# A change to a kernel

A Trainium2 kernel in raw Bass for eight cores. Each change is traced through the code before it is run; then its result is given, and at the end why.

## The inputs

From the reference program:

~~~python
D_MODEL = 2048
BATCH = 8
SEQ = 2048
DEPTH = 4
CHUNK = 64
QBLK = 128
EPS = 1e-6
A_HEADS = 8
A_NOPE = 128
A_ROPE = 64
A_VDIM = 128
A_QLORA = 512
A_KVLORA = 256
ROPE_THETA = 10000.0
B_HEADS = 8
B_HDIM = 128
B_PREV = 8
B_BAND = (B_PREV + 1) * CHUNK
REL_CLIP = 128
SG_WIDTH = D_MODEL
SG_GROUPS = 8
SG_LEN = 128
A_WIDTH = A_HEADS * A_VDIM
B_WIDTH = B_HEADS * B_HDIM
AB_WIDTH = A_WIDTH + B_WIDTH
AB_IN = A_QLORA + A_KVLORA + A_ROPE + 3 * B_WIDTH + AB_WIDTH
N_EVEN = (DEPTH + 1) // 2
N_ODD = DEPTH // 2
kernel_name = "hybrid_mla_bandattn_gmlp_sandwich_adaln"
def setup_inputs(seed: int = 0) -> dict:
    key = jax.random.key(seed)
    ks = jax.random.split(key, 20)
    f32 = jnp.float32
    nrm = lambda k, shp, s: jax.random.normal(k, shp, f32) * s
    return {
        "x": nrm(ks[0], (BATCH, SEQ, D_MODEL), 1.0),
        "c": nrm(ks[1], (BATCH, D_MODEL), 1.0),
        "w_mod": nrm(ks[2], (DEPTH, D_MODEL, 3 * D_MODEL), 0.5 * D_MODEL ** -0.5),
        "b_mod": nrm(ks[3], (DEPTH, 3 * D_MODEL), 0.01),
        "g_pre": 1.0 + nrm(ks[4], (DEPTH, D_MODEL), 0.05),
        "g_post": 1.0 + nrm(ks[5], (DEPTH, D_MODEL), 0.05),
        "ab_w_in": nrm(ks[6], (N_EVEN, D_MODEL, AB_IN), D_MODEL ** -0.5),
        "a_g_q": 1.0 + nrm(ks[7], (N_EVEN, A_QLORA), 0.05),
        "a_w_uq": nrm(ks[8], (N_EVEN, A_QLORA, A_HEADS * (A_NOPE + A_ROPE)), A_QLORA ** -0.5),
        "a_g_kv": 1.0 + nrm(ks[9], (N_EVEN, A_KVLORA), 0.05),
        "a_w_ukv": nrm(ks[10], (N_EVEN, A_KVLORA, A_HEADS * (A_NOPE + A_VDIM)), A_KVLORA ** -0.5),
        "b_rel_bias": nrm(ks[11], (N_EVEN, B_HEADS, 2 * REL_CLIP + 1), 0.5),
        "ab_w_out": nrm(ks[12], (N_EVEN, AB_WIDTH, D_MODEL), AB_WIDTH ** -0.5),
        "sg_w_in": nrm(ks[13], (N_ODD, D_MODEL, 3 * SG_WIDTH), D_MODEL ** -0.5),
        "sg_ln_g": 1.0 + nrm(ks[14], (N_ODD, SG_WIDTH), 0.05),
        "sg_ln_b": nrm(ks[15], (N_ODD, SG_WIDTH), 0.01),
        "sg_w_s": nrm(ks[16], (N_ODD, SG_GROUPS, SG_LEN, SG_LEN), 0.5 * SG_LEN ** -0.5),
        "sg_b_s": 1.0 + nrm(ks[17], (N_ODD, SG_GROUPS, SG_LEN), 0.05),
        "sg_w_out": nrm(ks[18], (N_ODD, SG_WIDTH, D_MODEL), SG_WIDTH ** -0.5),
    }
~~~

## The kernel

This version passes the check below. Parts that the changes do not touch are left out, as marked.

~~~python
import numpy as np
from contextlib import ExitStack
import concourse.bass as bass
import concourse.mybir as mybir
from concourse.bass_utils import run_bass_kernel_spmd
F32 = mybir.dt.float32
BF16 = mybir.dt.bfloat16
AF = mybir.ActivationFunctionType
ALU = mybir.AluOpType
AX = mybir.AxisListType
S = 2048
D = 2048
DEPTH = 4
EPS = 1e-6
NEG = -30000.0
CE = ("pe", "act", "dve", "pool")
class Tok:
    __slots__ = ("name", "w", "r", "closed", "pr", "psum", "at", "hold")
    ALL = []
    def __init__(self, name, psum=False):
        self.name = name
        self.psum = psum
        self.reset()
        Tok.ALL.append(self)
    def reset(self):
        self.w = {}
        self.r = {}
        self.pr = {}
        self.closed = False
        self.at = 0
        self.hold = 0
# ... lines 32 to 35 left out
class Prog:
# ... lines 37 to 76 left out
    def op(self, eng, fn, r=(), w=(), wp=(), sig=True, dma=False, wl=False):
# ... lines 78 to 111 left out
        for t in wp:
            _merge(waits, t.r)
            if not t.closed:
                _merge(waits, t.pr)
        if eng == "pe":
            waits.pop("pe", None)
        elif xs:
# ... lines 119 to 130 left out
            else:
                waits.pop(eng, None)
# ... lines 133 to 142 left out
        else:
            pr, pw, pwp = self.pend[eng]
# ... lines 145 to 159 left out
        self.stream[eng].append((waits, fn, inc))
        if self.hook is not None and not wl and not self.pend["pe"][0]:
            self.hook()
    def emit(self, eng, e):
        seen = {}
        for waits, fn, inc in self.stream[eng]:
            for k, v in waits.items():
                if seen.get(k, 0) >= v:
                    continue
                seen[k] = v
                e.wait_ge(self.semh(k), v)
            if fn is not None:
                ins = fn(e)
                if inc is not None:
# ... lines 174 to 176 left out
def build(depth=DEPTH, stop=None):
    Tok.ALL = []
    nc = bass.Bass("TRN2", target_bir_lowering=False)
    def din(name, shape, dt=F32):
        return nc.dram_tensor(name, list(shape), dt, kind="ExternalInput").ap()
    def dscr(name, shape, dt):
        return nc.dram_tensor(name, list(shape), dt).ap()
    x_in = din("x", [S, D])
    ccol = din("ccol", [128, 16])
    w_mod = din("w_mod", [4, D, 6144])
    b_mod = din("b_mod", [4, 6144])
# ... lines 188 to 196 stand in the diff
    crep = din("crep", [128, 16])
    ab_w_out = din("ab_w_out", [2, D, D])
    sg_w_in = din("sg_w_in", [2, D, 6144])
    lng_col = din("lng_col", [128, 32])
    lnb_col = din("lnb_col", [128, 32])
    sg_w_s = din("sg_w_s", [2, 8, 128, 128])
# ... lines 203 to 209 stand in the diff
    QN = dscr("QN", [8, 128, S], BF16)
    QR = dscr("QR", [4, 128, S], BF16)
    KN = dscr("KN", [8, 128, S], BF16)
    VA = dscr("VA", [S, 1024], BF16)
    BQ = dscr("BQ", [8, 128, S], BF16)
    BK = dscr("BK", [8, 128, S], BF16)
    BV = dscr("BV", [S, 1024], BF16)
    GT = dscr("GT", [S, D], BF16)
    UG = dscr("UG", [16, 128, S], BF16)
    VR = dscr("VR", [S, D], F32)
    es = ExitStack()
    with es:
        def sb(name, shape, dt):
            return es.enter_context(nc.sbuf_tensor(name, list(shape), dt))
        A = sb("A", [128, 16 * 2048], BF16)
        A3 = A[:].rearrange("p (k t) -> p k t", t=2048)
        AR = sb("AR", [128, 142 * 512], BF16)
        WB = [AR[:, 8192 * i:8192 * (i + 1)] for i in range(4)]
        SL = [AR[:, 32768 + 4096 * i:32768 + 4096 * (i + 1)] for i in range(8)]
        HB = [AR[:, 65536 + 2048 * i:65536 + 2048 * (i + 1)] for i in range(2)]
        row = AR[0:1, 69632:70656].bitcast(F32)
        brow = AR[0:1, 70656:71680].bitcast(F32)
        grow = AR[0:1, 71680:72704].bitcast(F32)
        PS = es.enter_context(nc.psum_tensor("PS", [128, 4096], F32))
        identb = sb("identb", [128, 128], BF16)
        onesb = sb("onesb", [128, 128], BF16)
# ... lines 236 to 248 stand in the diff
        H_t = [Tok("H%d" % i) for i in range(16)]
        HB_t = [Tok("HB%d" % i) for i in range(2)]
        PS_t = [Tok("PS%d" % i, psum=True) for i in range(8)]
        c_t = Tok("consts")
        st_t = [Tok("st%d" % i) for i in range(5)]
        row_t = Tok("row")
        brow_t = Tok("brow")
        grow_t = Tok("grow")
        M_t = [Tok("M%d" % i) for i in range(12)]
        X_t = {id(XS[0]): [Tok("XA%d" % i) for i in range(16)], id(XS[1]): [Tok("XB%d" % i) for i in range(16)],
               id(out): [Tok("out%d" % i) for i in range(16)], id(x_in): [Tok("xin%d" % i) for i in range(16)]}
        QN_t = [Tok("QN%d" % i) for i in range(8)]
        QR_t = [Tok("QR%d" % i) for i in range(4)]
        KN_t = [Tok("KN%d" % i) for i in range(8)]
        VA_t = Tok("VA")
        BQ_t = [Tok("BQ%d" % i) for i in range(8)]
        BK_t = [Tok("BK%d" % i) for i in range(8)]
        BV_t = Tok("BV")
        GT_t = [Tok("GT%d" % i) for i in range(4)]
        UG_t = [Tok("UG%d" % i) for i in range(16)]
        VR_t = [Tok("VR%d" % i) for i in range(16)]
        def H(i):
            return SL[i // 2][:, (i % 2) * 2048:(i % 2) * 2048 + 2048]
        def H32(i):
            return H(i).bitcast(F32)
        def Fs(j):
            return SL[j].bitcast(F32)
        def F_t(j):
            return [H_t[2 * j], H_t[2 * j + 1]]
        def bank(b):
            return PS[:, b * 512:(b + 1) * 512]
        def Ag(k, g):
            return A_t[k][4 * g:4 * g + 4]
        def mm(o, lhsT, rhs, start, stop, r, w, sig):
            P.op("pe", lambda e: e.matmul(o, lhsT, rhs, start=start, stop=stop), r=r, w=w, sig=sig)
        def act(o, i, func, r, w=(), wp=(), bias=None, scale=None, accum=None):
            kw = {}
            if bias is not None:
                kw["bias"] = bias
            if scale is not None:
                kw["scale"] = scale
            if accum is not None:
                kw["accum_out"] = accum
            P.op("act", lambda e: e.activation(out=o, in_=i, func=func, **kw), r=r, w=w, wp=wp)
        def ts(eng, o, i, s1, s2, op0, op1, r, w=(), wp=()):
            if s2 is None:
                P.op(eng, lambda e: e.tensor_scalar(o, i, s1, None, op0), r=r, w=w, wp=wp)
            else:
                P.op(eng, lambda e: e.tensor_scalar(o, i, s1, s2, op0, op1), r=r, w=w, wp=wp)
        def stt(eng, o, i0, sc, i1, op0, op1, r, w=(), wp=()):
            P.op(eng, lambda e: e.scalar_tensor_tensor(o, i0, sc, i1, op0, op1), r=r, w=w, wp=wp)
        def tt(eng, o, i0, i1, op, r, w=(), wp=()):
            P.op(eng, lambda e: e.tensor_tensor(o, i0, i1, op), r=r, w=w, wp=wp)
        def cp(eng, o, i, r, w=(), wp=()):
            P.op(eng, lambda e: e.tensor_copy(o, i), r=r, w=w, wp=wp)
        def recip(o, i, r, w=(), wp=()):
            P.op("dve", lambda e: e.reciprocal(o, i), r=r, w=w, wp=wp)
        def mset(eng, o, val, w=(), wp=()):
            P.op(eng, lambda e: e.memset(o, val), w=w, wp=wp)
        def dma(q, o, i, r=(), w=(), wp=(), slow=False):
            if slow:
                P.op(q, lambda e: e.dma_start(out=o, in_=i, allow_slow_non_contiguous=True), r=r, w=w, wp=wp, dma=True)
            else:
                P.op(q, lambda e: e.dma_start(out=o, in_=i), r=r, w=w, wp=wp, dma=True)
        def chk(name):
            if stop == name:
                raise _Stop()
        rr = {"bank": 0, "fm": 0, "w": 0, "st": 0, "b6": 0, "mod": 0}
        def nb():
            b = rr["bank"] % 8
            rr["bank"] += 1
            return b
        def nfm():
            b = 4 * (rr["fm"] % 2)
            rr["fm"] += 1
            return b
        plan = {"bufs": [], "fns": [], "ready": [], "k": 0, "issued": 0}
        WBUF = {"W%d" % i: (WB[i], [WB_t[i]]) for i in range(4)}
# ... lines 327 to 335 left out
        def wload_generic(buf, issue_fn):
            k = plan["k"]
            plan["k"] += 1
            if P.hook is None:
                plan["fns"].append(issue_fn)
                plan["ready"].append(max(t.at for t in WBUF[buf][1]))
                issue_fn()
            elif plan["issued"] <= k:
                wpump(k)
        def ring():
            rr["w"] += 1
            return "W%d" % ((rr["w"] - 1) % 4)
        def wload(src, nkc, ncols, bufcols=None, col_off=0, buf=None):
            bufcols = bufcols or ncols
            buf = buf or ring()
            ap, toks = WBUF[buf]
            view = ap[:, 0:nkc * bufcols].rearrange("p (k c) -> p k c", c=bufcols)
            def issue():
                P.op("pool", lambda e: e.dma_start(out=view[:, :, col_off:col_off + ncols], in_=src.rearrange("(k p) c -> p k c", p=128)),
                     w=toks, dma=True, wl=True)
            wload_generic(buf, issue)
            return view, toks
        def consts():
            dma("pool", identb[:], ident_d[:, :], w=[c_t])
# ... lines 360 to 371 stand in the diff
                return
            l, cg = mod_seq[n]
            c0 = (cg % 4) * 512
            dma("sp", brow, b_mod[l:l + 1, cg * 512:(cg + 1) * 512], w=[brow_t])
            if cg // 4 == 1:
                dma("sp", grow, g_pre[l:l + 1, c0:c0 + 512], w=[grow_t])
            elif cg // 4 == 2:
                dma("sp", grow, g_post[l:l + 1, c0:c0 + 512], w=[grow_t])
        def mod_group(l, cg, b=None):
# ... lines 381 to 385 left out
            wv, wt = wload(w_mod[l, :, cg * 512:(cg + 1) * 512], 16, 512)
            kind = cg // 4
            c0 = (cg % 4) * 512
            if b is None:
                b = nb()
            for kc in range(16):
                mm(bank(b)[0:1, :], csT[:, kc:kc + 1], wv[:, kc, :], kc == 0, kc == 15, r=wt + [c_t], w=[PS_t[b]], sig=(kc == 15))
            tt("dve", row, bank(b)[0:1, :], brow, ALU.add, r=[PS_t[b], brow_t], w=[row_t])
# ... lines 394 to 400 left out
        tail = []
# ... lines 402 to 409 left out
        def tick():
            keep = []
            for n, fn in tail:
                if n <= 1:
                    fn()
                else:
                    keep.append((n - 1, fn))
            tail[:] = keep
        def b6():
            rr["b6"] += 1
            return (rr["b6"] - 1) % 6
# ... lines 421 to 426 left out
        def norm_stages(l_out, l_next, Xprev, Xnext):
            AR_, BR_ = 6, 7
            cols = {}
# ... lines 430 to 435 left out
            def newst(t_):
                si = rr["st"] % 5
                rr["st"] += 1
                cols[t_] = (si, si * 12)
# ... lines 440 to 448 left out
            def s2(t_):
                si, c = cols[t_]
                s_ = [st_t[si]]
                y, x = Fs(ys(t_)), Fs(xs(t_))
                h, ht = HB[t_ % 2], HB_t[t_ % 2]
                act(h, x, AF.Square, r=F_t(xs(t_)), w=s_ + [ht], accum=st[:, c + 7:c + 8])
                act(st[:, c + 8:c + 9], st[:, c + 7:c + 8], AF.Sqrt, r=s_, w=s_, bias=EPS, scale=1.0 / D)
                recip(st[:, c + 9:c + 10], st[:, c + 8:c + 9], r=s_, w=s_)
                stt("dve", y, x, st[:, c + 9:c + 10], Fs(AR_), ALU.mult, ALU.mult, r=F_t(xs(t_)) + F_t(AR_) + s_, w=F_t(ys(t_)))
                tt("pool", h, y, Fs(BR_), ALU.add, r=F_t(ys(t_)) + F_t(BR_), w=[ht])
                ht.hold += 1
            def s3(t_):
                h, ht = HB[t_ % 2], HB_t[t_ % 2]
                ht.hold -= 1
                for q in range(2):
                    b = 6 + q
                    tp = bank(b).bitcast(BF16)
                    for j in range(8):
                        fc = 8 * q + j
                        o, i_ = tp[:, j * 128:(j + 1) * 128], h[:, fc * 128:(fc + 1) * 128]
                        P.op("pe", lambda e, o=o, i_=i_: e.transpose(o, i_, identb[:]), r=[ht, c_t], w=[PS_t[b]], sig=(j == 7))
                    dst = A3[:, 8 * q:8 * q + 8, t_ * 128:(t_ + 1) * 128]
                    src = tp.rearrange("p (c t) -> p c t", t=128)
                    act(dst, src, AF.Copy, r=[PS_t[b]], w=[A_t[8 * q + j][t_] for j in range(8)])
            def hold2(t_):
                return F_t(xs(t_)) + F_t(ys(t_)) + F_t(AR_) + F_t(BR_)
            return load, newst, s1, s2, s3, cols, hold2
        def norm0():
            rep_load(6, 1)
            rep_load(7, 0)
# ... lines 479 to 492 stand in the diff
            for cg in range(4):
                ws.append(wload(w_out_l[:, cg * 512:(cg + 1) * 512], 16, 512, buf=bufs[cg]))
            rep_load(0, l * 3 + 2)
            load(0)
            def more():
                load(1)
                if make_h:
                    rep_load(6, l * 3 + 4)
                    rep_load(7, l * 3 + 3)
            if not tail:
# ... lines 503 to 508 left out
            for u, (t_, cg) in enumerate(units):
                wv, wt = ws[cg]
                if cg == 0:
                    newst(t_)
                b = b6()
                for kc in range(16):
                    mm(bank(b), A3[:, kc, t_ * 128:(t_ + 1) * 128], wv[:, kc, :], kc == 0, kc == 15,
# ... lines 516 to 520 left out
                act(bank(b), bank(b), AF.Square, r=[PS_t[b]], w=[st_t[si]] if cg == 0 else [], wp=[] if cg == 0 else [st_t[si]],
                    accum=st[:, c + cg:c + cg + 1])
# ... lines 523 to 538 left out
        def fm_unit(wv, wt, cols, nkc, rhs_fn, b, tg, M=128):
            for kc in range(nkc):
                rhs, rt = rhs_fn(kc, tg)
                mm(bank(b)[0:M, :], wv[:, kc, cols], rhs, kc == 0, kc == nkc - 1, r=wt + rt, w=[PS_t[b]], sig=(kc == nkc - 1))
            tick()
        def fm_block(wv, wt, cols, nkc, rhs_fn, b0, M=128, banks=None):
            for kc in range(nkc):
                for tg in range(4):
                    rhs, rt = rhs_fn(kc, tg)
                    b = b0 + tg
                    mm(bank(b)[0:M, :], wv[:, kc, cols], rhs, kc == 0, kc == nkc - 1, r=wt + rt, w=[PS_t[b]], sig=(kc == nkc - 1))
        def rhs_A(kc, tg):
            return A3[:, kc, tg * 512:(tg + 1) * 512], Ag(kc, tg)
        def tm_tile(t_, rhs_fn, nkc, lhs_fn):
            b = nb()
            for kc in range(nkc):
                lhsT, lt = lhs_fn(kc, t_)
                rhs, rt = rhs_fn(kc)
                mm(bank(b), lhsT, rhs, kc == 0, kc == nkc - 1, r=lt + rt, w=[PS_t[b]], sig=(kc == nkc - 1))
            return b
        def lhs_A(kc, t_):
            return A3[:, kc, t_ * 128:(t_ + 1) * 128], [A_t[kc][t_]]
        ev = {"i": 0}
        def evac_copy(o, i_, r, w=(), wp=()):
            ev["i"] += 1
            if ev["i"] % 2 == 0:
# ... lines 565 to 638 stand in the diff
                b0 = nfm()
                fm_block(wkv, wkt, slice(h * 256, h * 256 + 128), 2, rhs_ckv, b0)
                hi = eh[ek % 4]
                ek += 1
                for tg in range(4):
# ... lines 644 to 698 stand in the diff
                return H(12 + k // 4)[:, 512 * (k % 4):512 * (k % 4) + 512 * n], PTA_t[k:k + n]
            def slab(c0):
                if len(mods) > 12:
                    mods.pop(0)()
                return wload(w_in[:, c0:c0 + 512], 16, 512)
            def fm_cols(c0, dst, dst_t):
                for blk in range(8):
                    if blk % 4 == 0:
                        wv_, wt_ = slab(c0 + blk * 128)
                    b0 = nfm()
                    fm_block(wv_, wt_, slice((blk % 4) * 128, (blk % 4) * 128 + 128), 16, rhs_A, b0)
                    o, ot = stage(4 * (blk % 2), 4)
                    for tg in range(4):
                        evac_copy(o[:, tg * 512:(tg + 1) * 512], bank(b0 + tg), r=[PS_t[b0 + tg]], w=[ot[tg]])
                    dma("sp", dst[blk], o, r=ot, w=[dst_t[blk]])
            def tm_cols(c0, fn, dst, dst_t):
                wv_, wt_ = slab(c0)
                for t_ in range(16):
                    b = tm_tile(t_, lambda kc: (wv_[:, kc, :], wt_), 16, lhs_A)
                    o, ot = stage(t_ % 8, 1)
                    fn(o, bank(b), r=[PS_t[b]], w=ot)
                    dma("sp", dst[t_ * 128:(t_ + 1) * 128, :], o, r=ot, wp=[dst_t])
            fm_cols(832, BQ, BQ_t)
            early(0)
            fm_cols(1856, BK, BK_t)
            for cg in range(2):
                tm_cols(2880 + cg * 512, evac_copy, BV[:, cg * 512:(cg + 1) * 512], BV_t)
            early(1)
            for cg in (0, 2, 1, 3):
                tm_cols(3904 + cg * 512, lambda o, i_, r, w: act(o, i_, AF.Silu, r=r, w=w), GT[:, cg * 512:(cg + 1) * 512], GT_t[cg])
                if cg == 2:
                    early(2)
            while len(mods) > 12:
                mods.pop(0)()
# ... lines 733 to 739 stand in the diff
                ch.w = dict(parent.w)
                ch.r = dict(parent.r)
                ch.pr = dict(parent.pr)
                ch.closed = parent.closed
        def tok_join(parent, children):
            w, r, pr = {}, {}, {}
            for ch in children:
                _merge(w, ch.w)
                _merge(r, ch.r)
                _merge(r, ch.w)
                _merge(pr, ch.pr)
            parent.w, parent.r, parent.pr, parent.closed = w, r, pr, True
        SS_t = [Tok("SS%d" % k) for k in range(16)]
        KV_t = [Tok("KV%d" % k) for k in range(8)]
        PTA_t = [Tok("PTA%d" % k) for k in range(8)]
        PTB_t = [Tok("PTB%d" % k) for k in range(4)]
        TP_t = [Tok("TP%d" % k) for k in range(4)]
# ... lines 757 to 781 left out
        def attn(i, KRz):
# ... lines 783 to 816 left out
            TP = [H(14)[:, k * 256:(k + 1) * 256] for k in range(4)]
            bt = [H32(15)[:, k * 256:(k + 1) * 256] for k in range(2)]
            scl = {"a": 192.0 ** -0.5, "b": 128.0 ** -0.5}
            def kv(kind, n):
                k = 2 * (n % 2) + (kind == "b")
                lo, mid, hi = kvr[k]
# ... lines 823 to 868 left out
            def run(mods):
# ... lines 870 to 900 left out
                def s_stage(x):
# ... lines 902 to 905 left out
                    kind, n, G, first, last, tl, masks, bias = it
# ... lines 907 to 946 left out
                def pv_stage(x):
# ... lines 948 to 950 left out
                    kind, n, G, first, last, tl, masks, bias = it
# ... lines 952 to 963 left out
                def evict(x, kind, n, G, ob):
# ... lines 965 to 978 left out
                    def trans():
                        tb_ = take_o()
                        tp = bank(tb_).bitcast(BF16)
                        for q in range(2):
                            o, i_ = tp[:, q * 128:(q + 1) * 128], TP[ti][:, q * 128:(q + 1) * 128]
# ... lines 984 to 1014 left out
        def odd_layer(i):
            w_in = sg_w_in[i]
# ... lines 1017 to 1056 left out
            for cg in range(4):
                wu, wut = wload(w_in[:, cg * 512:(cg + 1) * 512], 16, 512, buf=Wn(2 * (cg % 2)))
                wg, wgt = wload(w_in[:, 4096 + cg * 512:4096 + (cg + 1) * 512], 16, 512, buf=Wn(2 * (cg % 2) + 1))
                for cb in range(4):
                    fc = cg * 4 + cb
                    cs_ = slice(cb * 128, (cb + 1) * 128)
# ... lines 1063 to 1133 left out
            for t_ in range(16):
                c = (t_ % 4) * 32
                s_ = [BN_t[t_ % 4]]
                for cg in range(4):
                    u += 1
                    wv, wt = vs[cg]
# ... lines 1140 to 1146 left out
                    if cg == 3:
                        P.op("dve", lambda e, o=bn[:, c + 24:c + 26], i_=bn[:, c:c + 24]: e.bn_aggr(o, i_), r=s_, w=s_)
                        act(bn[:, c + 26:c + 27], bn[:, c + 25:c + 26], AF.Sqrt, r=s_, w=s_, bias=EPS, scale=1.0)
                        recip(bn[:, c + 27:c + 28], bn[:, c + 26:c + 27], r=s_, w=s_)
                        stt("dve", bn[:, c + 28:c + 29], bn[:, c + 24:c + 25], -1.0, bn[:, c + 27:c + 28], ALU.mult, ALU.mult, r=s_, w=s_)
                        vn = H(14 + t_ % 2)
                        for k_ in range(4):
                            act(vn[:, k_ * 512:(k_ + 1) * 512], bank(held[k_]), AF.Identity, r=[PS_t[held[k_]]] + s_, wp=[H_t[14 + t_ % 2]],
                                bias=bn[:, c + 28:c + 29], scale=bn[:, c + 27:c + 28])
                        for q in range(4):
                            tasks.setdefault(u + 1 + q, []).append(later([H_t[10], H_t[12 + t_ % 2], H_t[14 + t_ % 2]] + F_t(4), lambda t_=t_, q=q: spatial(t_, q)))
                    for fn in tasks.pop(u, []):
                        fn()
            for u_ in sorted(tasks):
                for fn in tasks[u_]:
                    tail.append((u_ - u, fn))
            tail.append((max(tasks) - u, lambda: (tok_join(H_t[11], TM_t), tok_join(row_t, BN_t + [LN_t]))))
            return [Wn(2), Wn(3), Wn(0), Wn(1)]
        TM_t = [Tok("TM%d" % k) for k in range(2)]
        LN_t = Tok("LN")
        def whole():
            consts()
            chk("const")
# ... lines 1170 to 1177 stand in the diff
                if l == 0:
                    mods = [(lambda b=None, cg=cg: mod_group(0, cg, b)) for cg in range(8, 12)]
                    mods += [(lambda b=None, l1=l1, cg=cg: mod_group(l1, cg, b)) for l1 in (1, 2) for cg in range(12)]
                elif l == 2:
# ... lines 1182 to 1188 stand in the diff
                    w_out_l = ab_w_out[i]
                else:
                    bufs = odd_layer(i)
                    w_out_l = sg_w_out[i]
                chk("mix%d" % l)
                Xnext = out if l + 1 == depth else XS[(l + 1) % 2]
                out_norm(l, w_out_l, Xcur, Xnext, l + 1 < depth, bufs)
                chk("out%d" % l)
                Xcur = Xnext
            tail_flush()
        def reset_all():
            P.reset()
            for t in Tok.ALL:
# ... lines 1202 to 1207 left out
            tail[:] = []
# ... lines 1209 to 1216 left out
        fin = {}
# ... lines 1218 to 1220 left out
        with nc.Block() as block:
# ... lines 1222 to 1234 left out
            def _(e):
                P.emit("sp", e)
        build.stats = {e: len(s) for e, s in P.stream.items()}
    return nc
def _host_inputs(inputs, b):
    f = np.float32
    x = np.ascontiguousarray(inputs["x"][b], dtype=f)
    c = np.asarray(inputs["c"][b], dtype=f)
    def col(v):
        return np.ascontiguousarray(np.asarray(v, dtype=f).reshape(-1, 128).T)
    def cols(m):
        return np.ascontiguousarray(np.concatenate([col(m[l]) for l in range(m.shape[0])], axis=1))
    tab = np.asarray(inputs["b_rel_bias"], dtype=f)
    kk = np.arange(64)[:, None]
    cc = np.arange(320)[None, :]
    idx = np.minimum(cc - kk + 128, 256)
    TB = tab[:, :, idx]
    tb4 = np.full((2, 8, 128, 256), NEG, dtype=f)
    tb4[:, :, 0:64, :] = TB[:, :, :, 0:256]
    tb4[:, :, 64:128, 64:256] = TB[:, :, :, 0:192]
    tb3 = np.empty((2, 8, 128, 128), dtype=f)
    tb3[:, :, 0:64, :] = TB[:, :, :, 128:256]
    tb3[:, :, 64:128, :] = TB[:, :, :, 64:192]
    crep = np.ascontiguousarray(np.broadcast_to(tab[:, :, 256].reshape(1, 16), (128, 16)), dtype=f)
# ... lines 1259 to 1271 stand in the diff
        "ident": np.eye(128, dtype=f), "ropecs": cs,
    }
    return {k: np.ascontiguousarray(np.asarray(v, dtype=f)) for k, v in d.items()}
_NC = {}
def kernel(**inputs):
    inputs = {k: np.asarray(v) for k, v in inputs.items()}
    if DEPTH not in _NC:
        _NC[DEPTH] = build(DEPTH)
    nc = _NC[DEPTH]
    shared = None
    in_maps = []
    for b in range(8):
        m = _host_inputs(inputs, b) if shared is None else dict(shared)
        if shared is None:
            shared = m
        else:
            m["x"] = np.ascontiguousarray(inputs["x"][b], dtype=np.float32)
            m["ccol"] = np.ascontiguousarray(np.asarray(inputs["c"][b], dtype=np.float32).reshape(-1, 128).T)
        in_maps.append(m)
    res = run_bass_kernel_spmd(nc, in_maps, core_ids=list(range(8)))
    return np.stack([np.asarray(r["out"]) for r in res.results], axis=0).astype(np.float32)
~~~

## The check

Each version is built for the chip and then run in the instruction-level simulator with its race detector on. The run must end, and the outputs must be finite and agree with the reference within bounds. A version can fail by a data race, a semaphore race, a deadlock, NaN or inf, wrong values, a read of memory that it has not written, or a refusal by the build. The simulator fills memory that was never written with NaN and refuses most reads of bytes that still belong to an earlier tile. The race detector takes semaphore waits and drains, with what follows from them, as order. Queue order serves between TensorE's matmuls and transposes, except in the row-tile case below; on another engine it does not order a compute instruction's write after an earlier compute instruction's read, whatever the distance. It also counts as data races, when nothing orders them, two engines on one PSUM bank and 32-partition quadrant, reads included; two matmuls from different row tiles of one tiling mode into one bank and quadrant; and two Pool instructions in which different Q7 cores both read or both write the same 16 partitions, the cores being counted from each operand's start partition. A wait on an engine's compute instruction covers its earlier compute instructions. Most reads of SBUF or PSUM bytes last written under another tensor's name are refused, padding included.

## Change 1, to the kernel above

~~~diff
--- before.py
+++ after.py
@@ -188,9 +188,9 @@
     g_pre = din("g_pre", [4, D])
     g_post = din("g_post", [4, D])
     ab_w_in = din("ab_w_in", [2, D, 5952])
-    gq_col = din("gq_col", [128, 8])
+    a_g_q = din("a_g_q", [2, 512])
     a_w_uq = din("a_w_uq", [2, 512, 1536])
-    gkv_col = din("gkv_col", [128, 4])
+    a_g_kv = din("a_g_kv", [2, 256])
     a_w_ukv = din("a_w_ukv", [2, 256, 2048])
     tb4 = din("tb4", [2, 8, 128, 256])
     tb3 = din("tb3", [2, 8, 128, 128])
@@ -203,7 +203,7 @@
     sg_b_s = din("sg_b_s", [2, 1024])
     sg_w_out = din("sg_w_out", [2, D, D])
     ident_d = din("ident", [128, 128])
-    ropecs = din("ropecs", [128, S])
+    ropecs = din("ropecs", [128, 1024])
     out = nc.dram_tensor("out", [S, D], F32, kind="ExternalOutput").ap()
     XS = [dscr("XA", [S, D], F32), dscr("XB", [S, D], F32)]
     MROW = dscr("MROW", [12, D], F32)
@@ -236,13 +236,10 @@
         onesf = sb("onesf", [128, 128], F32)
         csT = sb("csT", [128, 16], BF16)
         ccol_t = AR[:, 71680:71712].bitcast(F32)
-        gq_t = sb("gq_t", [128, 8], F32)
-        gkv_t = sb("gkv_t", [128, 4], F32)
         crep_t = sb("crep_t", [128, 16], F32)
         lng_t = AR[:, 69632 + 256:69632 + 288].bitcast(F32)
         lnb_t = AR[:, 69632 + 288:69632 + 320].bitcast(F32)
         st = sb("st", [128, 60], F32)
-        fold3 = sb("fold3", [128, 192], BF16)
         P = Prog(nc, es)
         A_t = [[Tok("A%d_%d" % (k, t)) for t in range(16)] for k in range(16)]
         WB_t = [Tok("WB%d" % i) for i in range(4)]
@@ -360,12 +357,8 @@
             mset("dve", onesb[:], 1.0, wp=[c_t])
             mset("dve", onesf[:], 1.0, wp=[c_t])
             dma("sp", ccol_t, ccol[:, :], w=[grow_t])
-            dma("sp", gq_t[:], gq_col[:, :], wp=[c_t])
-            dma("sp", gkv_t[:], gkv_col[:, :], wp=[c_t])
             dma("sp", crep_t[:], crep[:, :], wp=[c_t])
             act(csT[:], ccol_t, AF.Silu, r=[grow_t], wp=[c_t])
-            mset("dve", fold3[:], 0.0, w=[c_t])
-            tt("dve", fold3[:, 64:128], identb[:, 0:64], identb[:, 64:128], ALU.add, r=[c_t], w=[c_t])
         mod_seq = [(0, cg) for cg in (4, 5, 6, 7, 0, 1, 2, 3, 8, 9, 10, 11)] + [(l, cg) for l in (1, 2, 3) for cg in range(12)]
         def mod_pre(n):
             if n >= len(mod_seq):
@@ -479,14 +472,15 @@
             load, newst, s1, s2, s3, cols, hold2 = norm_stages(None, 0, x_in, None)
             load(0)
             load(1)
-            for t_ in range(16):
-                newst(t_)
-                s2(t_)
+            def step(t_):
+                if 2 <= t_ <= 17:
+                    s3(t_ - 2)
+                if t_ < 16:
+                    newst(t_)
+                    s2(t_)
                 if t_ + 2 < 16:
                     load(t_ + 2)
-                if t_ >= 1:
-                    s3(t_ - 1)
-            tail.append((0, lambda: s3(15)))
+            return step
         def out_norm(l, w_out_l, Xprev, Xnext, make_h, bufs):
             load, newst, s1, s2, s3, cols, hold2 = norm_stages(l, l + 1, Xprev, Xnext)
             ws = []
@@ -565,74 +559,101 @@
                 act(o, i_, AF.Copy, r=r, w=w, wp=wp)
             else:
                 cp("dve", o, i_, r=r, w=w, wp=wp)
-        def even_layer(i, mods):
+        LRN_t = [Tok("LR%d" % k) for k in range(6)]
+        RT_t = [Tok("RT%d" % i) for i in range(4)]
+        def rope_tm(src, srct, ngr, t_, ta, tb, dst, rtok, wtok):
+            cs_ = H32(0)[:, t_ * 64:t_ * 64 + 64]
+            c_b = cs_[:, 0:32].unsqueeze(1).to_broadcast([128, 2 * ngr, 32])
+            s_b = cs_[:, 32:64].unsqueeze(1).to_broadcast([128, 2 * ngr, 32])
+            v3 = src.rearrange("p (g c) -> p g c", c=32)
+            tt("dve", ta.rearrange("p (g c) -> p g c", c=32), v3, c_b, ALU.mult, r=srct + [H_t[0]], w=[rtok])
+            tt("dve", tb.rearrange("p (g c) -> p g c", c=32), v3, s_b, ALU.mult, r=srct + [H_t[0]], wp=[rtok])
+            ta4, tb4_, d4 = [z.rearrange("p (g h c) -> p g h c", h=2, c=32) for z in (ta, tb, dst)]
+            tt("dve", d4[:, :, 0, :], ta4[:, :, 0, :], tb4_[:, :, 1, :], ALU.subtract, r=[rtok], w=[wtok])
+            tt("dve", d4[:, :, 1, :], ta4[:, :, 1, :], tb4_[:, :, 0, :], ALU.add, r=[rtok], wp=[wtok])
+        def even_layer(i, mods, pre):
             w_in = ab_w_in[i]
-            CS = Fs(4)
-            dma("sp", CS, ropecs[:, :], w=F_t(4))
-            cqn = [H(0), H(1), H(2), H(3)]
-            ckvn = [H(4), H(5)]
-            sq_h = [H32(6), H32(7)]
-            rst_h = H32(11)
-            Tt = H(11)[:, 1024:1536]
+            tok_split(H_t[1], LRN_t[0:3])
+            dma("sp", H32(0), ropecs[:, :], w=[H_t[0]])
+            gq_r, gkv_r = H32(1)[:, 0:512], H32(1)[:, 512:768]
+            ta_s, tb_s = H32(1)[:, 768:832], H32(1)[:, 832:896]
+            dma("sp", gq_r, a_g_q[i:i + 1, :].broadcast_to([128, 512]), w=[LRN_t[0]])
+            dma("sp", gkv_r, a_g_kv[i:i + 1, :].broadcast_to([128, 256]), wp=[LRN_t[0]])
+            tok_split(row_t, LRN_t[3:6])
+            rw = AR[:, 69632:70656]
+            cq_s, ckv_s, KT = rw[:, 0:512], rw[:, 512:768], rw[:, 768:960]
+            mset("dve", KT, 0.0, w=[LRN_t[5]])
+            wv, wt = wload(w_in[:, 0:512], 16, 512)
+            wv1, wt1 = wload(w_in[:, 512:832], 16, 320)
+            bc_, bd_ = ring(), ring()
+            cq_ap, cq_tk = WBUF[bc_]
+            ck_ap, ck_tk = WBUF[bd_]
+            cqn = [cq_ap[:, 2048 * k:2048 * k + 2048] for k in range(4)]
+            ckvn = [ck_ap[:, 2048 * k:2048 * k + 2048] for k in range(2)]
             KRz = [(H(10), H_t[10]), (HB[1], HB_t[1])]
-            foldA, foldB = fold3[:, 64:192], fold3[:, 0:128]
-            def kr_fold(src_bank, tg):
-                tt("dve", Tt, bank(src_bank), CS[:, tg * 512:(tg + 1) * 512], ALU.mult, r=[PS_t[src_bank]] + F_t(4), w=[H_t[11]])
-                for fold, (dst, dst_tok) in zip((foldA, foldB), KRz):
-                    bf = nb()
-                    mm(bank(bf), fold, Tt, True, True, r=[H_t[11], c_t], w=[PS_t[bf]], sig=True)
-                    evac_copy(dst[:, tg * 512:(tg + 1) * 512], bank(bf), r=[PS_t[bf]], wp=[dst_tok])
-            def lowrank_group(wv, wt, ncb, g_t, gcol0, outs, with_kr):
-                for tg in range(4):
-                    for cb in range(ncb):
-                        for kc in range(16):
-                            mm(bank(cb), wv[:, kc, cb * 128:(cb + 1) * 128], A3[:, kc, tg * 512:(tg + 1) * 512],
-                               kc == 0, kc == 15, r=wt + Ag(kc, tg), w=[PS_t[cb]], sig=(kc == 15))
-                        tick()
-                    if with_kr:
-                        for kc in range(16):
-                            mm(bank(2), wv[:, kc, 256:384], A3[:, kc, tg * 512:(tg + 1) * 512],
-                               kc == 0, kc == 15, r=wt + Ag(kc, tg), w=[PS_t[2]], sig=(kc == 15))
-                    sbk = 4 + (tg % 2)
-                    for cb in range(ncb):
-                        sq = sq_h[cb % 2][:, (cb // 2 % 2) * 512:(cb // 2 % 2) * 512 + 512]
-                        sq_tok = H_t[6 + cb % 2]
-                        act(sq, bank(cb), AF.Square, r=[PS_t[cb]], w=[sq_tok])
-                        mm(bank(sbk), onesf[:], sq, cb == 0, cb == ncb - 1, r=[sq_tok, c_t], w=[PS_t[sbk]], sig=True)
-                    rst = rst_h[:, 0:512]
-                    act(rst, bank(sbk), AF.Sqrt, r=[PS_t[sbk]], w=[H_t[11]], bias=EPS, scale=1.0 / (ncb * 128))
-                    recip(rst, rst, r=[H_t[11]], w=[H_t[11]])
-                    for cb in range(ncb):
-                        o, ot = outs[cb]
-                        stt("dve", o[:, tg * 512:(tg + 1) * 512], bank(cb), g_t[:, gcol0 + cb:gcol0 + cb + 1], rst, ALU.mult, ALU.mult,
-                            r=[PS_t[cb], H_t[11], c_t], wp=[ot])
-                    if with_kr:
-                        kr_fold(2, tg)
-            wv, wt = wload(w_in[:, 0:512], 16, 512)
-            wv1, wt1 = wload(w_in[:, 512:832], 16, 320, bufcols=384)
-            lowrank_group(wv, wt, 4, gq_t, i * 4, [(cqn[k], H_t[k]) for k in range(4)], False)
-            chk("g0")
-            ts("dve", wv1[:, :, 320:352], wv1[:, :, 288:320], -1.0, None, ALU.mult, None, r=wt1, wp=wt1)
-            cp("dve", wv1[:, :, 352:384], wv1[:, :, 256:288], r=wt1, wp=wt1)
-            lowrank_group(wv1, wt1, 2, gkv_t, i * 2, [(ckvn[k], H_t[4 + k]) for k in range(2)], True)
+            lr = {"n": 0}
+            def lr_stats(t_, bc, bk):
+                lr["n"] += 1
+                sc = H32(1)[:, 896 + 8 * (t_ % 2):904 + 8 * (t_ % 2)]
+                tk = [LRN_t[1 + t_ % 2]]
+                act(cq_s, bank(bc), AF.Square, r=[PS_t[bc]], w=[LRN_t[3]] + tk, scale=512.0 ** -0.5, accum=sc[:, 0:1])
+                act(ckv_s, bank(bk)[:, 0:256], AF.Square, r=[PS_t[bk]], w=[LRN_t[4]], wp=tk, scale=256.0 ** -0.5, accum=sc[:, 1:2])
+                act(sc[:, 2:4], sc[:, 0:2], AF.Sqrt, r=tk, w=tk, bias=EPS, scale=1.0)
+                recip(sc[:, 4:6], sc[:, 2:4], r=tk, w=tk)
+                stt("dve", cq_s, bank(bc), sc[:, 4:5], gq_r, ALU.mult, ALU.mult, r=[PS_t[bc], LRN_t[0]] + tk, w=[LRN_t[3]])
+                stt("dve", ckv_s, bank(bk)[:, 0:256], sc[:, 5:6], gkv_r, ALU.mult, ALU.mult, r=[PS_t[bk], LRN_t[0]] + tk, w=[LRN_t[4]])
+                rope_tm(bank(bk)[:, 256:320], [PS_t[bk]], 1, t_, ta_s, tb_s, KT[:, 64:128], RT_t[0], LRN_t[5])
+            def lr_trans(t_):
+                b = 6 + t_ % 2
+                tp = bank(b).bitcast(BF16)
+                srcs = [(cq_s[:, 128 * k:128 * k + 128], LRN_t[3]) for k in range(4)]
+                srcs += [(ckv_s[:, 128 * k:128 * k + 128], LRN_t[4]) for k in range(2)]
+                srcs += [(KT[:, 64:192], LRN_t[5]), (KT[:, 0:128], LRN_t[5])]
+                for j, (i_, tk) in enumerate(srcs):
+                    o = tp[:, j * 128:(j + 1) * 128]
+                    P.op("pe", lambda e, o=o, i_=i_: e.transpose(o, i_, identb[:]), r=[tk, c_t], w=[PS_t[b]], sig=(j == 7))
+                ts_ = slice(t_ * 128, (t_ + 1) * 128)
+                act(cq_ap.rearrange("p (k t) -> p k t", t=2048)[:, :, ts_], tp[:, 0:512].rearrange("p (k t) -> p k t", t=128), AF.Copy,
+                    r=[PS_t[b]], wp=cq_tk)
+                act(ck_ap.rearrange("p (k t) -> p k t", t=2048)[:, :, ts_], tp[:, 512:1024].rearrange("p (k t) -> p k t", t=128), AF.Copy,
+                    r=[PS_t[b]], wp=ck_tk)
+            if pre is not None:
+                pre(0)
+                pre(1)
+                pre(2)
+            for t_ in range(16):
+                if pre is not None:
+                    pre(t_ + 3)
+                bc = b6()
+                for kc in range(16):
+                    mm(bank(bc), A3[:, kc, t_ * 128:(t_ + 1) * 128], wv[:, kc, :], kc == 0, kc == 15,
+                       r=[A_t[kc][t_]] + wt, w=[PS_t[bc]], sig=(kc == 15))
+                tick()
+                if t_ > 0:
+                    lr_trans(t_ - 1)
+                bk = b6()
+                for kc in range(16):
+                    mm(bank(bk)[:, 0:320], A3[:, kc, t_ * 128:(t_ + 1) * 128], wv1[:, kc, :], kc == 0, kc == 15,
+                       r=[A_t[kc][t_]] + wt1, w=[PS_t[bk]], sig=(kc == 15))
+                tick()
+                lr_stats(t_, bc, bk)
+            lr_trans(15)
             chk("g1")
-            if len(mods) > 12:
-                mods.pop(0)()
+            for k in range(2):
+                dma("sp", KRz[k][0], ck_ap[:, 4096 + 2048 * k:6144 + 2048 * k], r=ck_tk, w=[KRz[k][1]])
+            tok_join(H_t[1], LRN_t[0:3])
+            tok_join(row_t, LRN_t[3:6])
             wkv, wkt = wload(a_w_ukv[i], 2, 2048)
             wkv4 = wkv.rearrange("p k (h c) -> p k h c", c=256)
             bq_ = ring()
-            wq4 = WBUF[bq_][0].rearrange("p (k h c) -> p k h c", k=4, c=256)
+            wq4 = WBUF[bq_][0][:, 0:6144].rearrange("p (k h c) -> p k h c", k=4, c=192)
             wqt = WBUF[bq_][1]
             def wq_issue():
-                for kc in range(4):
-                    o, i_ = wq4[:, kc, :, 0:192], a_w_uq[i, kc * 128:(kc + 1) * 128, :].rearrange("p (h c) -> p h c", c=192)
-                    P.op("pool", lambda e, o=o, i_=i_: e.dma_start(out=o, in_=i_),
-                         w=wqt if kc == 0 else [], wp=[] if kc == 0 else wqt, dma=True, wl=True)
+                P.op("pool", lambda e: e.dma_start(out=WBUF[bq_][0][:, 0:6144].rearrange("p (k c) -> p k c", c=1536), in_=a_w_uq[i].rearrange("(k p) c -> p k c", p=128)),
+                     w=wqt, dma=True, wl=True)
             wload_generic(bq_, wq_issue)
-            ts("dve", wq4[:, :, :, 192:224], wq4[:, :, :, 160:192], -1.0, None, ALU.mult, None, r=wqt, wp=wqt)
-            cp("dve", wq4[:, :, :, 224:256], wq4[:, :, :, 128:160], r=wqt, wp=wqt)
             def rhs_ckv(kc, tg):
-                return ckvn[kc][:, tg * 512:(tg + 1) * 512], [H_t[4 + kc]]
+                return ckvn[kc][:, tg * 512:(tg + 1) * 512], ck_tk
             eh = [12, 13, 14, 15]
             ek = 0
             for h in range(8):
@@ -644,55 +665,54 @@
                     evac_copy(H(hi)[:, tg * 512:(tg + 1) * 512], bank(b0 + tg), r=[PS_t[b0 + tg]], wp=[H_t[hi]])
                 dma("sp", KN[h], H(hi), r=[H_t[hi]], w=[KN_t[h]])
             for t_ in range(16):
+                hi = eh[ek % 4]
+                ek += 1
                 for half in range(2):
                     b = tm_tile(t_, lambda kc: (wkv4[:, kc, 4 * half:4 * half + 4, 128:256], wkt), 2,
-                                lambda kc, t2: (ckvn[kc][:, t2 * 128:(t2 + 1) * 128], [H_t[4 + kc]]))
-                    hi = eh[ek % 4]
-                    ek += 1
-                    o = H(hi)[:, 0:512]
-                    evac_copy(o, bank(b), r=[PS_t[b]], w=[H_t[hi]])
-                    dma("sp", VA[t_ * 128:(t_ + 1) * 128, half * 512:(half + 1) * 512], o, r=[H_t[hi]], wp=[VA_t])
+                                lambda kc, t2: (ckvn[kc][:, t2 * 128:(t2 + 1) * 128], ck_tk))
+                    evac_copy(H(hi)[:, half * 512:half * 512 + 512], bank(b), r=[PS_t[b]], wp=[H_t[hi]])
+                dma("sp", VA[t_ * 128:(t_ + 1) * 128, :], H(hi)[:, 0:1024], r=[H_t[hi]], wp=[VA_t])
             chk("kv")
-            tok_split(H_t[11], RT_t)
-            pend_fold = []
-            def fold_go():
-                pr, tg, tp, o, ot, fin = pend_fold.pop(0)
-                bf = nb()
-                T0, T1 = [H(11)[:, (2 * tp + k) * 512:(2 * tp + k + 1) * 512] for k in range(2)]
-                mm(bank(bf), foldA, T0, True, False, r=[RT_t[2 * tp], c_t], w=[PS_t[bf]], sig=False)
-                mm(bank(bf), foldB, T1, False, True, r=[RT_t[2 * tp + 1], c_t], w=[PS_t[bf]], sig=True)
-                evac_copy(o[:, tg * 512:(tg + 1) * 512], bank(bf), r=[PS_t[bf]], wp=[ot])
-                if fin:
-                    dma("sp", QR[pr], o, r=[ot], w=[QR_t[pr]])
+            tok_split(H_t[3], RT_t[2:4])
+            qr_p = []
+            def qr_trans():
+                t_ = qr_p.pop(0)
+                QT = H(3)[:, 512 * (t_ % 2):512 * (t_ % 2) + 512]
+                b = nb()
+                tp = bank(b).bitcast(BF16)
+                for j in range(4):
+                    o, i_ = tp[:, j * 128:(j + 1) * 128], QT[:, j * 128:(j + 1) * 128]
+                    P.op("pe", lambda e, o=o, i_=i_: e.transpose(o, i_, identb[:]), r=[RT_t[2 + t_ % 2], c_t], w=[PS_t[b]], sig=(j == 3))
+                hs = 4 + (t_ // 4) % 2
+                sv = H(hs).rearrange("p (j t) -> p j t", t=512)
+                act(sv[:, :, (t_ % 4) * 128:(t_ % 4) * 128 + 128], tp[:, 0:512].rearrange("p (j t) -> p j t", t=128), AF.Copy,
+                    r=[PS_t[b]], wp=[H_t[hs]])
+                if t_ % 4 == 3:
+                    tg = t_ // 4
+                    dma("sp", QR[:, :, tg * 512:(tg + 1) * 512].rearrange("j p t -> p j t"), sv, r=[H_t[hs]], wp=QR_t)
+            def qr_unit(t_):
+                b = nb()
+                for kc in range(4):
+                    mm(bank(b), cqn[kc][:, t_ * 128:(t_ + 1) * 128], wq4[:, kc, :, 128:192], kc == 0, kc == 3,
+                       r=wqt + cq_tk, w=[PS_t[b]], sig=(kc == 3))
+                rope_tm(bank(b), [PS_t[b]], 8, t_, H32(2)[:, 0:512], H32(2)[:, 512:1024], H(3)[:, 512 * (t_ % 2):512 * (t_ % 2) + 512],
+                        H_t[2], RT_t[2 + t_ % 2])
+                qr_p.append(t_)
             for h in range(8):
-                b0 = nfm()
-                for kc in range(4):
-                    for tg in range(4):
-                        mm(bank(b0 + tg), wq4[:, kc, h, 0:128], cqn[kc][:, tg * 512:(tg + 1) * 512], kc == 0, kc == 3,
-                           r=wqt + [H_t[kc]], w=[PS_t[b0 + tg]], sig=(kc == 3))
                 hi = eh[ek % 4]
                 ek += 1
                 for tg in range(4):
-                    evac_copy(H(hi)[:, tg * 512:(tg + 1) * 512], bank(b0 + tg), r=[PS_t[b0 + tg]], wp=[H_t[hi]])
+                    b = nb()
+                    for kc in range(4):
+                        mm(bank(b), wq4[:, kc, h, 0:128], cqn[kc][:, tg * 512:(tg + 1) * 512], kc == 0, kc == 3,
+                           r=wqt + cq_tk, w=[PS_t[b]], sig=(kc == 3))
+                    act(H(hi)[:, tg * 512:(tg + 1) * 512], bank(b), AF.Copy, r=[PS_t[b]], wp=[H_t[hi]])
+                    if tg % 2 == 0:
+                        qr_unit(2 * h + tg // 2)
+                    elif qr_p:
+                        qr_trans()
                 dma("sp", QN[h], H(hi), r=[H_t[hi]], w=[QN_t[h]])
-                if h % 2 == 0:
-                    continue
-                hi = eh[ek % 4]
-                ek += 1
-                for tg in range(4):
-                    tp = tg % 2
-                    for k in range(2):
-                        br = nb()
-                        for kc in range(4):
-                            mm(bank(br), wq4[:, kc, h - 1 + k, 128:256], cqn[kc][:, tg * 512:(tg + 1) * 512],
-                               kc == 0, kc == 3, r=wqt + [H_t[kc]], w=[PS_t[br]], sig=(kc == 3))
-                        tt("dve", H(11)[:, (2 * tp + k) * 512:(2 * tp + k + 1) * 512], bank(br), CS[:, tg * 512:(tg + 1) * 512], ALU.mult,
-                           r=[PS_t[br]] + F_t(4), w=[RT_t[2 * tp + k]])
-                    pend_fold.append((h // 2, tg, tp, H(hi), H_t[hi], tg == 3))
-                    if len(pend_fold) > 1:
-                        fold_go()
-                fold_go()
-            tok_join(H_t[11], RT_t)
+            tok_join(H_t[3], RT_t[2:4])
             chk("q")
             early, at_run = attn(i, KRz)
             def stage(k, n):
@@ -733,7 +753,6 @@
             chk("inproj")
             at_run(mods)
         bt_t = [Tok("bt%d" % i) for i in range(2)]
-        RT_t = [Tok("RT%d" % i) for i in range(4)]
         def tok_split(parent, children):
             assert not parent.hold
             for ch in children:
@@ -1170,8 +1189,7 @@
             for cg in (4, 5, 6, 7, 0, 1, 2, 3):
                 mod_group(0, cg)
             chk("mod")
-            norm0()
-            chk("norm0")
+            step0 = norm0()
             Xcur = x_in
             for l in range(depth):
                 mods = []
@@ -1182,7 +1200,7 @@
                     mods = [(lambda b=None, cg=cg: mod_group(3, cg, b)) for cg in range(12)]
                 i = l // 2
                 if l % 2 == 0:
-                    even_layer(i, mods)
+                    even_layer(i, mods, step0 if l == 0 else None)
                     while mods:
                         mods.pop(0)()
                     bufs = [ring() for _ in range(4)]
@@ -1259,13 +1277,14 @@
     half = 32
     freqs = (10000.0 ** (-np.arange(half, dtype=f) / f(half))).astype(f)
     ang = (np.arange(S, dtype=f)[None, :] * freqs[:, None]).astype(f)
-    cs = np.concatenate([np.cos(ang), np.cos(ang), np.sin(ang), np.sin(ang)], 0).astype(f)
+    cs = np.concatenate([np.cos(ang), np.sin(ang)], 0).astype(f)
+    cs = cs.reshape(64, 16, 128).transpose(2, 1, 0).reshape(128, 1024)
     d = {
         "x": x, "ccol": col(c),
         "w_mod": inputs["w_mod"], "b_mod": inputs["b_mod"],
         "g_pre": inputs["g_pre"], "g_post": inputs["g_post"],
-        "ab_w_in": inputs["ab_w_in"], "gq_col": cols(np.asarray(inputs["a_g_q"])), "a_w_uq": inputs["a_w_uq"],
-        "gkv_col": cols(np.asarray(inputs["a_g_kv"])), "a_w_ukv": inputs["a_w_ukv"],
+        "ab_w_in": inputs["ab_w_in"], "a_g_q": inputs["a_g_q"], "a_w_uq": inputs["a_w_uq"],
+        "a_g_kv": inputs["a_g_kv"], "a_w_ukv": inputs["a_w_ukv"],
         "tb4": tb4, "tb3": tb3, "crep": crep, "ab_w_out": inputs["ab_w_out"],
         "sg_w_in": inputs["sg_w_in"], "lng_col": cols(np.asarray(inputs["sg_ln_g"])), "lnb_col": cols(np.asarray(inputs["sg_ln_b"])),
         "sg_w_s": inputs["sg_w_s"], "sg_b_s": np.asarray(inputs["sg_b_s"], dtype=f).reshape(2, 1024), "sg_w_out": inputs["sg_w_out"],
~~~

### Trace

1. Hunks in order.
- Inputs: `gq_col`/`gkv_col` become row tensors `a_g_q`, `a_g_kv`; `ropecs` becomes [128,1024].
- SBUF: `gq_t`, `gkv_t`, `fold3` go; `consts` loses their writers.
- `norm0`: returns `step`, with `s3` two steps behind `s2`.
- `even_layer`: token-major low rank with banks from `b6()` and 6/7, using H(0), H(1) and the row region; two ring buffers hold `cqn`, `ckvn`, KR. Rope now sits on DVE, with PE transposes.
- kv/q part: `wq4` with c=192, one VA DMA per tile, QR through H(2), H(3), H(4), H(5).
- `RT_t` moves up; `whole` passes `step0`; the host builds a new table.

2. Removed names. `fold3`, `gq_t`, `gkv_t` and `CS` have no remaining printed reader. `c_t` now ends with wp entries: the identb DMA, msets, crep DMA and csT act. Readers with `r=[c_t]` still name every one of those writers.

3. Does `step` feed tiles in time? Before t=0 the calls are pre(0), pre(1), pre(2), pre(3), so s3(0) and s3(1) are issued and A[.][0] is written. At t=7, pre(10) issues s3(8). At t=14, pre(17) issues s3(15); at t=15, pre(18) does nothing. HB: step(t) issues s3(t-2) before s2(t) writes HB[t%2], and the hold falls before it rises. Loads: load(t+2) follows s2(t) as before and stops at 15.

4. Does norm0 share slot 0 with the rope table? `out_norm` does `rep_load(0, l * 3 + 2)` and uses the same `norm_stages`, so xs/ys must avoid slot 0 while that row lives. Their definitions are left out. `even_layer`'s own uses of H(10), H(2), H(3) come only after the interleaved loop.

5. Layer 2 start: could a deferred tail entry still read slot 0? `hold2` lists xs, ys, 6 and 7 only. Each unit squares its bank in place, so the product with the slot-0 row presumably precedes that in the unit; those lines are left out. `tok_split` would also assert on a hold of H_t[1]. The tail's s3(15) comes well before the t=15 matmul, after 30 ticks; the old code gave tile group 3 only 12.

6. Low-rank values, t=0. bc holds 512 columns, bk 320. Square with scale 512^-0.5 and accum gives the mean in sc[0], ckv in sc[1] with 256^-0.5. Sqrt with EPS and reciprocal give sc[4:6]. sc spans 896..911 of the 1024 floats in H32(1); gq 0..511, gkv 512..767, ta 768..831, tb 832..895 are disjoint. The stt operands are PSUM, [P,1] and SBUF: one PSUM input, legal.

7. Cross-engine reads of one bank. ACT squares bc and bk; DVE's stt needs sc[4:6], which comes after both squares through sqrt and recip. Rope reads bk later on DVE. The next PE write waits on PS_t readers. Banks 6/7 are shared by s3 and `lr_trans` through PS_t[6], PS_t[7]; b6() stays in 0..5. No pair is left open.

8. RT_t[0] guards ta_s/tb_s but is not split from H_t[1]. Is the first write in layer 2 ordered after earlier accesses? The gq DMA has `w=[LRN_t[0]]`, a child of H_t[1], so it waits on the old users; stt on DVE waits on that DMA and precedes rope in the same stream, so the order carries over. At exit `tok_join(H_t[1], LRN_t[0:3])` omits RT_t[0]. The last rope outputs are written to KT under LRN_t[5]; transposes wait for them, ACT evacuates, and the KRz DMAs wait on ck_tk on SP. Every later PE product from ckvn waits on ck_tk as well, so later work on PE, ACT, DVE and SP is behind the rope. Attention's first write to H(1) is left out.

9. rope_tm reuse: the next ta write has `w=[rtok]` and waits on both earlier reading tts; tb follows that wait on the same queue. KT: mset zeros 192 columns, rope fills 64..127. KT[:,64:192] transposes to rope rows 0..63 with zeros below, KT[:,0:128] to zeros above. The old foldA/foldB produced the same placement.

10. Rope formula: x1·cos − x2·sin, then x2·cos + x1·sin. The old path negated 288:320 and swapped, which is the same. Host: (64,16,128)→(128,16,64), column t·64+c, cos at 0..31 and sin at 32..63. That matches `cs_`.

11. Ring in layer 0: W0=wv, W1=wv1, W2=cq, W3=ck, then wkv=W0, wq=W1, first slab W2. Can the pump load W2 while cqn is read? `ready` takes the max `t.at` of that buffer at the first pass's issue; PE reads with `r=wqt + cq_tk` touch the token, so the load becomes ready only after them. The DMA also takes `w=toks`, hence waits on those reads. A pumped load has all its predecessors emitted already, so no cycle forms on the Pool queue.

12. ACT writes to cq use `wp=cq_tk`: the first waits on t.r, PE's reads of the previous weights. Transposed block widths: 4·128 bf16 for cq, 4·128 for ckv0, ckv1, KR low, KR high, 2 KiB in all, one bank. KRz copies read 4096..6143 and 6144..8191 of the same buffer, both fully written over 16 tiles.

13. wq: 4·1536=6144 columns, viewed k,h,192; nope 0:128, rope 128:192. The rope rhs [128,8,64] gives 512 outputs, one bank. `qr_unit` gets 2h + tg//2 at tg 0 and 2; trans at 1 and 3. All 16 units are transposed; at t=3,7,11,15 a DMA writes four pairs by 512 tokens. Slots 4,5 alternate, and at t=8 the wp waits on the DMA read. Column block j holds heads 2j and 2j+1, the QR pair layout.

14. VA: two evacuations into 0:512 and 512:1024 with wp, then one full-row DMA reading H_t[hi]; four slots rotate and wp waits on the read.

15. Row region: rw is 69632..70655, disjoint from brow and grow; mod_group writes `row` outside this section, since the old pop after g1 is gone and `while len(mods) > 12` still drains them. The removed pop carried no wait others need.

16. Legality: PE transposes bf16 to bf16 PSUM; ACT reads it; the broadcasts have step 0 on a middle dim of an input. Pool gets no PSUM operand. DRAM row broadcast into SBUF repeats a source only, which the Trainium skill's DMA page allows ("A source may repeat").

17. Weighing: no fault follows from the printed lines. The riskiest access is ta_s/tb_s under RT_t[0], closed by the stt with `r=[..., LRN_t[0]]` on entry and by the transposes reading LRN_t[5] on exit. What remains is hidden slot choice in `norm_stages` and attention. The forecast is a pass.

Verdict before the run: it passes the check (chance of passing: 77 in 100).

### Result

The version passed the check.

## Why change 1 passed

A near version failed with a data race:

~~~text
RaceCondition: Single-core race (core 0)
WRITE(AR) without proper synchronization with prior op READ(AR) which is PE instruction #1033, but this WRITE is only synchronized with PE instructions through #1032.
Prior Instruction I-1189 :  PE Matmult out=[dt.bfloat16@PS_set+7168:[[8192, 128], [1, 128]]] in=[dt.bfloat16@identb_set:[[128, 128], [1, 128]], dt.bfloat16@AR_set+69632:[[72704, 128], [1, 128]]] start_tensor_calc=True stop_tensor_calc=True is_transpose=True tile_size=(128, 128) tile_position=(0, 0) 
[cut]
~~~

From that version to this one:

~~~diff
--- before.py
+++ after.py
@@ -474,4 +474,6 @@
             load(1)
             def step(t_):
+                if 2 <= t_ <= 17:
+                    s3(t_ - 2)
                 if t_ < 16:
                     newst(t_)
@@ -479,6 +481,4 @@
                 if t_ + 2 < 16:
                     load(t_ + 2)
-                if 1 <= t_ <= 16:
-                    s3(t_ - 1)
             return step
         def out_norm(l, w_out_l, Xprev, Xnext, make_h, bufs):
@@ -621,7 +621,8 @@
                 pre(0)
                 pre(1)
+                pre(2)
             for t_ in range(16):
                 if pre is not None:
-                    pre(t_ + 2)
+                    pre(t_ + 3)
                 bc = b6()
                 for kc in range(16):
@@ -637,8 +638,6 @@
                 tick()
                 lr_stats(t_, bc, bk)
+            lr_trans(15)
             chk("g1")
-            if len(mods) > 12:
-                mods.pop(0)()
-            lr_trans(15)
             for k in range(2):
                 dma("sp", KRz[k][0], ck_ap[:, 4096 + 2048 * k:6144 + 2048 * k], r=ck_tk, w=[KRz[k][1]])
~~~

The easiest break is in the reused row region. `rw = AR[:, 69632:70656]` holds `cq_s`, `ckv_s` and `KT`, while `row` is partition 0 of the same columns. `tok_split(row_t, LRN_t[3:6])` moves ordering to the children, so an access through `row_t` inside the split sees none of their accesses. That follows from the kernel's own token code.

The near version ran `mods.pop(0)()` after `lr_stats(15)` but before `lr_trans(15)`. `mod_group` then wrote `row` with `w=[row_t]`, waiting for its own matmuls. The message's transpose reads `AR_set+69632`, which is `cq_s`, into `PS_set+7168`. At 1024 bf16 columns a bank that is bank 7, where `lr_trans(15)` writes. The transpose is #1033, and the write was ordered only through #1032, likely the last matmul of `mod_group`. The message does not print the writer; the DVE add into `row` is likely. In the DVE stream the add follows tile 15's stt writes, and nothing orders it after the transposes, so in the near version it could overwrite partition 0 of that scratch before they read it.

This version drops that pop and runs `lr_trans(15)` at once. `tok_join(row_t, LRN_t[3:6])` then stands before the next `mod_group`, in `slab`, so its write waits for the transposes. In the kernel before the change, this region was not low-rank scratch, so the same pop was harmless.

The trace in hindsight. The forecast was right. Step 15 decided it: "mod_group writes `row` outside this section". It did not name the line that makes this safe, `tok_join(row_t, LRN_t[3:6])`, and step 17 ranked `ta_s`/`tb_s` as the main risk instead.

Step 2 is false at "wp entries: the identb DMA": that DMA has `w=[c_t]`. Step 11 is false at "first slab W2": layer 0 has 4 + 24 = 28 entries in `mods`, so `slab` pops a `mod_group` first, which takes W2, and the slab takes W3.

Steps 4, 5 and 8 leaned on left-out lines for slot choice and attention. The pass settles these doubts for the simulator; on a chip they are not run.

To carry over. When a change splits a token and reuses its bytes as scratch, check that no call between the split and the join writes those bytes through the parent token, and that the last scratch read is issued before the join.
